# A change to a kernel

A Trainium2 kernel in Tile for eight cores. Each change is traced through the code before it is run; then its result is given, and at the end why.

## The inputs

From the reference program:

~~~python
D_MODEL = 1024
BATCH = 1
SEQ = 256
DEPTH = 2
CHUNK = 64
Q_BLOCK = 128
EPS = 1e-6
A_HEADS = 8
A_NOPE = 64
A_ROPE = 32
A_VDIM = 64
A_QLORA = 256
A_KVLORA = 128
ROPE_THETA = 10000.0
B_HEADS = 4
B_DIM = 64
POOL_WINDOWS = (2, 4, 8, 16)
POOL_CH = 64
A_WIDTH = A_HEADS * A_VDIM
B_WIDTH = B_HEADS * B_DIM
C_WIDTH = len(POOL_WINDOWS) * POOL_CH
D_MIX = A_WIDTH + B_WIDTH + C_WIDTH
A_IN = A_QLORA + A_KVLORA + A_ROPE
B_IN = 3 * B_WIDTH
D_IN = A_IN + B_IN + C_WIDTH
N_GROUPS = 4
EXPERTS_PER_GROUP = 8
TOP_K_INNER = 2
D_EXPERT = 256
kernel_name = 'hybrid_mla_stickbreak_pool_hmoe'
_drawn_inputs = setup_float32
def setup_float32(seed: int = 0) -> dict:
    key = jax.random.key(0)
    ks = jax.random.split(key, 20)
    L, D = DEPTH, D_MODEL
    def nrm(k, shape, fan_in):
        return jax.random.normal(k, shape, jnp.float32) * (fan_in ** -0.5)
    def gain(k, shape):
        return 1.0 + 0.02 * jax.random.normal(k, shape, jnp.float32)
    return {
        'x': jax.random.normal(ks[0], (BATCH, SEQ, D), jnp.float32),
        'norm1_g': gain(ks[1], (L, D)),
        'w_in': nrm(ks[2], (L, D, D_IN), D),
        'q_norm_g': gain(ks[3], (L, A_QLORA)),
        'w_uq': nrm(ks[4], (L, A_QLORA, A_HEADS * (A_NOPE + A_ROPE)), A_QLORA),
        'kv_norm_g': gain(ks[5], (L, A_KVLORA)),
        'w_ukv': nrm(ks[6], (L, A_KVLORA, A_HEADS * (A_NOPE + A_VDIM)), A_KVLORA),
        'pool_w': nrm(ks[7], (L, len(POOL_WINDOWS), POOL_CH, POOL_CH), POOL_CH),
        'pool_scale': gain(ks[8], (L, C_WIDTH)),
        'w_out': nrm(ks[9], (L, D_MIX, D), D_MIX),
        'norm2_g': gain(ks[10], (L, D)),
        'w_group': nrm(ks[11], (L, D, N_GROUPS), D),
        'b_group': 0.01 * jax.random.normal(ks[12], (L, N_GROUPS), jnp.float32),
        'w_expert': nrm(ks[13], (L, D, N_GROUPS * EXPERTS_PER_GROUP), D),
        'b_expert': 0.01 * jax.random.normal(ks[14], (L, N_GROUPS * EXPERTS_PER_GROUP), jnp.float32),
        'w_gate': nrm(ks[15], (L, N_GROUPS, EXPERTS_PER_GROUP, D, D_EXPERT), D),
        'w_up': nrm(ks[16], (L, N_GROUPS, EXPERTS_PER_GROUP, D, D_EXPERT), D),
        'w_down': nrm(ks[17], (L, N_GROUPS, EXPERTS_PER_GROUP, D_EXPERT, D), D_EXPERT),
        'final_g': gain(ks[18], (D,)),
    }
def setup_float32(seed=0):
    import zlib
    import numpy as np
    out = dict(_drawn_inputs(seed))
    spreads = {}
    factors = {'q_norm_g': 8.0, 'kv_norm_g': 2.823, 'b_group': 3.026, 'final_g': 8.481, 'b_expert': 3.218}
    for name, (base, spread) in spreads.items():
        noise = np.random.default_rng([zlib.crc32(name.encode()), seed]).standard_normal(out[name].shape)
        drawn = base * np.exp(spread * noise) if base else spread * noise
        out[name] = __import__('jax').numpy.asarray(drawn.astype(out[name].dtype))
    for name, factor in factors.items():
        out[name] = (out[name] * factor).astype(out[name].dtype)
    return out
def setup_inputs():
    return {k: jnp.asarray(v).astype(jnp.bfloat16) for k, v in setup_float32(0).items()}
~~~

## The kernel

This version passes the check below. Parts that the changes do not touch are left out, as marked.

~~~python
import numpy as np
import concourse.bass as bass
from concourse import mybir
BF = mybir.dt.bfloat16
F16 = mybir.dt.float16
F32 = mybir.dt.float32
U16 = mybir.dt.uint16
ALU = mybir.AluOpType
ACT = mybir.ActivationFunctionType
AX = mybir.AxisListType
ALLC = ("core_a", "core_b", "hbm")
G8 = [list(range(8))]
# ... lines 13 to 28 left out
for _n, _w in (("ident", 128), ("nident", 128), ("ident_big", 128), ("mneg", 128), ("lneg", 128), ("neg8", 128),
               ("utri", 128), ("ones", 128), ("iota1", 32)):
# ... lines 31 to 33 left out
def _consts():
# ... lines 35 to 41 left out
    put("ident_big", BIG * (p == c))
    put("mneg", -BIG * (p >= c))
# ... lines 44 to 46 left out
    put("ones", 1.0)
# ... lines 48 to 50 left out
    for g, w in enumerate((2, 4, 8, 16)):
# ... lines 52 to 72 left out
def kernel(tc, ins, outs):
    nc = tc.nc
    a16, es_np, wm_np, f32_np, mk_np = _consts()
    cc_d = nc.inline_tensor(np.concatenate([a16.view(np.uint16), f32_np.view(np.uint16)], 1), name="cc")
# ... lines 77 to 80 left out
    idb_d = nc.inline_tensor(np.eye(128).astype(ml_dtypes.bfloat16), name="idb")
# ... lines 82 to 84 left out
    with tc.sbuf_pool(name="cst", bufs=1) as cp, tc.sbuf_pool(name="wk", bufs=1) as wk, tc.sbuf_pool(name="wp", bufs=6) as wp, \
            tc.psum_pool(name="psa", bufs=5) as ppa, tc.psum_pool(name="psb", bufs=3) as ppb, \
            tc.manual_schedule(engines={mybir.EngineType.PE, mybir.EngineType.Activation, mybir.EngineType.DVE, mybir.EngineType.SP}):
        def ps(shape=(128, 512), dt=F32):
            return ppa.tile(list(shape), dt, tag="psa", name="psa")
        def psB(shape=(128, 512), dt=F32):
# ... lines 91 to 96 stand in the diff
        c16 = cct[:, 0:C16_W].bitcast(F16)
        cf = cct[:, C16_W:C16_W + 520].bitcast(F32)
        es = cp.tile([32, 1024], F16, name="es")
# ... lines 100 to 115 stand in the diff
        epst = {}
        for key, v in (("1", EPS), ("k", EPS * EPS), ("q", 96 * EPS * EPS), ("1024", 1024 * EPS)):
            epst[key] = cp.tile([128, 1], F32, name=f"eps{key}")
            nc.gpsimd.memset(epst[key][:], v)
        def keep_warm(n, after=None):
            pw_ = psB()
# ... lines 122 to 131 stand in the diff
        wr = [cp.tile([128, 36], BF, name=f"wr{l}") for l in range(2)]
        wrf = [cp.tile([128, 36], F32, name=f"wrf{l}") for l in range(2)]
        pw = [cp.tile([64, 32], BF, name=f"pw{l}") for l in range(2)]
        bias = cp.tile([128, 2, 36], BF, name="bias")
        wgu = [[None] * 4 for l in range(2)]
        wd = [cp.tile([128, 4, 2, 1024], BF, name=f"wd{l}") for l in range(2)]
        gbc = cp.tile([128, 128], BF, name="gbc")
        wmt = cp.tile([128, 384], F16, name="wmt")
        qk = [cp.tile([98, 2, 256], (F32, F16)[l], name=f"qk{l}") for l in range(2)]
        bulk = []
        def bdma(o, i):
            d = nc.sync.dma_start(out=o, in_=i)
            n = len(bulk)
            if n >= 4:
                tc.add_manual_dep(d.ins, bulk[n - 4].name, SYNC, reason="bulk pacing")
            bulk.append(d.ins)
        def gate(n, behind):
# ... lines 149 to 159 stand in the diff
                         (wA[l][:, :, 512:576], w[:, :, bass.ds(hb * 64 + 672, 64)]),
                         (wA[l][:, :, 576:608], w[:, :, bass.ds(pid * 32 + 928, 32)]),
                         (wA[l][:, :, 608:672], w[:, :, bass.ds(hb * 64 + 1184, 64)])):
                if l == 0:
                    nc.sync.dma_start(out=a, in_=b)
                else:
                    bdma(a, b)
        def load_small(l, eng):
            eng.dma_start(out=wuq[l][:, :, 0:96], in_=ins["w_uq"][l].rearrange("(k p) c -> p k c", p=128))
            eng.dma_start(out=wukv[l][:], in_=ins["w_ukv"][l])
        def swaps(l):
            e = (nc.gpsimd, nc.vector)[l]
            e.tensor_copy(wA[l][:, :, 416:432], wA[l][:, :, 400:416])
            e.tensor_copy(wA[l][:, :, 432:448], wA[l][:, :, 384:400])
            e.tensor_copy(wuq[l][:, :, 96:112], wuq[l][:, :, 80:96])
            e.tensor_copy(wuq[l][:, :, 112:128], wuq[l][:, :, 64:80])
        def load_small2(l, eng, eng2):
            nc.sync.dma_start(out=pw[l][:], in_=ins["pool_w"][l, bass.ds(hb, 1), :, bass.ds((pid % 2) * 32, 32)].rearrange("a c d -> (a c) d"))
            o = ins["w_out"][l]
# ... lines 179 to 181 left out
            eng2.dma_start(out=wr[l][:, 0:32], in_=ins["w_expert"][l])
            eng2.dma_start(out=wr[l][:, 32:36], in_=ins["w_group"][l])
        def load_moe(l):
            for e in range(4):
                wgu[l][e] = wp.tile([128, 8, 512], BF, tag="wgu", name=f"wgu{l}{e}")
                for hh in range(2):
                    ks = slice(hh * 4, hh * 4 + 4)
                    bdma(wgu[l][e][:, ks, 0:256], ins["w_gate"][l, 0, e].rearrange("(k p) f -> p k f", p=128)[:, ks])
                    bdma(wgu[l][e][:, ks, 256:512], ins["w_up"][l, 0, e].rearrange("(k p) f -> p k f", p=128)[:, ks])
            for e in range(4):
                for f in range(2):
                    bdma(wd[l][:, e, f], ins["w_down"][l, 0, e, f * 128:f * 128 + 128, :])
        R_G2, R_GQ, R_GK, R_FIN, R_PS = 0, 16, 20, 22, 30
        pq_ = nc.gpsimd.dma_start
        pq_(out=rowsq[0:4, :], in_=ins["q_norm_g"].rearrange("l (k p) -> (l k) p", p=128))
        pq_(out=rowsq[4:6, :], in_=ins["kv_norm_g"].rearrange("l (k p) -> (l k) p", p=128))
        pq_(out=qk[0][96:98], in_=mk_d[:, :, :])
        pq_(out=rows2[0:16, :], in_=ins["norm2_g"].rearrange("l (k p) -> (l k) p", p=128))
        pq_(out=rows2[30:32, 0:32], in_=ins["pool_scale"][:, :])
# ... lines 201 to 204 left out
        nc.sync.dma_start(out=wmt[:], in_=wm_d[bass.ds(hb, 1)].rearrange("a p c -> (a p) c"))
        load_small2(0, nc.sync, nc.gpsimd)
        nc.sync.dma_start(out=xsl[:], in_=x[0, :, bass.ds(nc.sync.snap(pid * 128), 128)].rearrange("(t p) d -> p t d", p=128))
        pq_(out=bias[:, :, 0:32], in_=ins["b_expert"][:, :].unsqueeze(0).broadcast_to([128, 2, 32]))
        pq_(out=bias[:, :, 32:36], in_=ins["b_group"][:, :].unsqueeze(0).broadcast_to([128, 2, 4]))
# ... lines 210 to 215 left out
        nc.sync.dma_start(out=gbc[:], in_=ins["final_g"][bass.ds(nc.sync.snap(pid * 128), 128)].unsqueeze(0).broadcast_to([128, 128]))
        load_moe(1)
        def C(n, rows=128):
            return c16[0:rows, C16[n][0]:C16[n][1]]
        gp = ps((128, 1024), BF)
        nc.tensor.transpose(gp[:, 0:16], rows1[:], idb[0:16, 0:16])
        g1c = cp.tile([128, 16], F32, name="g1c")
        nc.vector.tensor_copy(g1c[:], gp[:, 0:16])
        def act(o, i, f, **kw):
            return nc.scalar.activation(o, i, f, **kw)
        def rsq(o, i, key, scale=1.0, n=128):
            act(o, i, ACT.Ln, bias=epst[key][0:n, :], scale=scale)
            return act(o, o, ACT.Exp, scale=-0.5)
        xg = cp.tile([128, 8, 256], F16, name="xg0")
        x_all = cp.tile([128, 8, 2, 128], F16, name="x_all")
# ... lines 231 to 252 stand in the diff
        gsl = cp.tile([128, 4], F32, name="gsl")
        def prep_gains():
            gp2 = psB((128, 1024), BF)
            nc.tensor.transpose(gp2[:, 0:32], rows2[:], idb[0:32, 0:32])
            nc.vector.tensor_copy(gcol[:], gp2[:, 0:32])
        def prep_late(l):
            if l == 0:
                nc.vector.tensor_scalar_mul(g2x[:], gcol[:, R_G2:R_G2 + 16], 32.0)
                nc.vector.tensor_copy(gsl[:, 0:1], g1c[:, bass.ds(pid_v + 8, 1)])
                nc.vector.tensor_copy(gsl[:, 1:2], gcol[:, bass.ds(pid_v + R_G2, 1)])
                nc.vector.tensor_copy(gsl[:, 2:3], gcol[:, bass.ds(pid_v + (R_G2 + 8), 1)])
            nc.vector.tensor_scalar(wrf[l][:], wr[l][:], gsl[:, 1 + l:2 + l], 32.0, ALU.mult, ALU.mult)
# ... lines 265 to 271 stand in the diff
        lg_all = cp.tile([128, 8, 74], F32, name="lg_all")
        rec = cp.tile([128, 8, 128], F16, name="rec")
        va = cp.tile([128, 2, 128], F16, name="va")
        nc.gpsimd.memset(va[:], 1.0)
        def gather(dst, src, pat, how="repeat"):
            with tc.collective(replica_groups=G8, shared_outs=[dst], sems=1) as cc:
                (recv,) = cc.sems
                inc = cc.remote_dma_broadcast_einops(dst, src, remote_sem=recv, **{how: pat})
                cc.wait_inc(recv, inc, acquire=[dst])
        ones1 = onesf[:, 0:1]
# ... lines 282 to 288 stand in the diff
            dge = wk.tile([128, 2, 128], BF, name="dge")
            dgef = dge[:].rearrange("p t c -> p (t c)")
            rbc = wk.tile([128, 256], F32, name="rbc")
            rt_tok = wk.tile([128, 2], F32, name="rt_tok")
            csr = wk.tile([64, 256], F32, name="csr")
            def norms():
                for t in range(2):
                    nc.vector.tensor_scalar_mul(dg[:, t, :], idb[:], ssq[:, t:t + 1])
                nc.gpsimd.tensor_copy(dge[:], dg[:])
                pr_ = psB()
                nc.tensor.matmul(pr_[:, 0:256], onesf[:], dg[:].rearrange("p t c -> p (t c)"), start=True, stop=True)
                rsq(rbc[:], pr_[:, 0:256], "1", scale=1.0 / 1024)
                nc.gpsimd.tensor_tensor(csr[:], cf[0:64, 0:256], rbc[0:64, :], ALU.mult)
                rsq(rt_tok[:], ssq[:], "1", scale=1.0 / 1024)
            def proj(c0, parts, p=None):
                p = ps() if p is None else p
                n = 8 * len(parts)
                i = 0
                for xx in parts:
                    for k in range(8):
# ... lines 309 to 386 stand in the diff
            nc.tensor.matmul(sc[:, 128:384], qTl[:, 128:256], kTl[:, 0:256], start=True, stop=True)
            sT = ps()
            nc.tensor.matmul(sT[:, 0:256], kTl[:, 0:128], qTl[:, 0:256], start=True, stop=False, skip_group_check=True)
            nc.tensor.matmul(sT[:, 256:384], kTl[:, 128:256], qTl[:, 128:256], start=False, stop=False, skip_group_check=True)
            ez = wk.tile([128, 384], F32, name="ez")
            lz = wk.tile([128, 384], F32, name="lz")
            sp = wk.tile([128, 384], F16, name="sp")
            az = wk.tile([128, 384], F16, name="az")
            act(ez[:], z[:, 0:384], ACT.Exp, scale=0.125)
            nc.vector.tensor_scalar_min(ez[:], ez[:], float(2.0 ** 60))
            act(lz[:], ez[:], ACT.Ln, bias=1.0)
            mx = wk.tile([128, 2], F32, name="mx")
            dgm = wk.tile([128, 2, 128], BF, name="dgm")
            for t in range(2):
                a, b = ((0, 128), (128, 384))[t]
# ... lines 402 to 429 stand in the diff
            nc.tensor.matmul(z[:, 128:256], C("neg8"), sp[:, 256:384], start=False, stop=True, skip_group_check=True)
            act(az[:], z[:, 0:384], ACT.Exp, scale=0.125)
            pd = psB()
            nc.tensor.matmul(pd[0:64, 0:256], vu[:, 0, 32:96], wmt[:, 0:256], start=True, stop=False)
            nc.tensor.matmul(pd[0:64, 128:256], vu[:, 1, 32:96], wmt[:, 256:384], start=False, stop=True)
            dT = wk.tile([64, 256], F16, name="dT")
            nc.vector.tensor_copy(dT[:], pd[0:64, 0:256])
            mixed = wk.tile([128, 256], F16, name="mixed")
            pya = ps()
            nc.tensor.matmul(pya[:, 0:256], va[:, 0, :], pT[:, 0:256], start=True, stop=False)
            nc.tensor.matmul(pya[:, 128:256], va[:, 1, :], pT[:, 256:384], start=False, stop=True)
            if l == 0:
                prep_gains()
            pyc = psB()
            nc.tensor.matmul(pyc[0:32, 0:256], pw[l][:], dT[:], start=True, stop=True)
            pyb = psB()
            nc.tensor.matmul(pyb[0:32, 0:256], vu[:, 0, 0:32], az[:, 0:256], start=True, stop=False)
            last = nc.tensor.matmul(pyb[0:32, 128:256], vu[:, 1, 0:32], az[:, 256:384], start=False, stop=True)
            keep_warm(8, last)
            den = wk.tile([64, 256], F32, name="den")
            act(den[:], pya[64:128, 0:256], ACT.Ln)
            act(den[:], den[:], ACT.Exp, scale=-1.0)
            nc.vector.tensor_tensor(mixed[0:64, :], pya[0:64, 0:256], den[:], ALU.mult)
            nc.vector.tensor_scalar_mul(mixed[96:128, :], pyc[0:32, 0:256], gcol[0:32, R_PS + l:R_PS + l + 1])
            nc.vector.tensor_copy(mixed[64:96, :], pyb[0:32, 0:256])
            gather(every[:], mixed[:], "R p f -> S p R f")
            if l == 0:
                tpx = ps((128, 1024), BF)
                for t in range(2):
                    nc.tensor.transpose(tpx[:, t * 128:t * 128 + 128], xsl[:, t, :], idb[:])
                nc.vector.tensor_copy(xres[0][:], tpx[:, 0:256])
                nc.scalar.copy(xr16[0][:], tpx[:, 0:256])
            prep_late(l)
            pT2 = ps()
# ... lines 464 to 468 left out
            nc.vector.tensor_tensor(xn[:], pT2[:, 0:256], xcur[:], ALU.add)
            sqx = wk.tile([128, 256], BF, name="sqx")
            act(sqx[:], xn[:], ACT.Square)
            plg = ps()
# ... lines 473 to 478 left out
            gather(lg_all[:], lgs[:], "R p f -> S p R f")
            pK = psB()
            for t in range(2):
                for r in range(8):
                    nc.tensor.matmul(pK[:, t * 128:t * 128 + 128], every[:, r, t * 128:t * 128 + 128], wo[l][:, r, :], start=(r == 0), stop=False)
                last = nc.tensor.matmul(pK[:, t * 128:t * 128 + 128], xr16[l][:, t * 128:t * 128 + 128], C("ident"), start=False, stop=True)
            keep_warm(14, last)
            xk = wk.tile([128, 2, 128], F16, name="xk")
            nc.scalar.copy(xk[:].rearrange("p t d -> p (t d)"), pK[:, 0:256])
            gather(x_all[:].rearrange("p r t d -> p r (t d)"), xk[:].rearrange("p t d -> p (t d)"), "R p f -> S p R f")
            ls = wk.tile([128, 2, 37], F32, name="ls")
            rt = wk.tile([128, 2], F32, name="rt")
            m = nc.vector.tensor_reduce(rt[:], lg_all[:, :, 36:74:37].rearrange("p r c -> p c r"), AX.X, ALU.add)
            if l == 0:
                gate(20, m)
            rsq(rt[:], rt[:], "1024")
            nc.vector.tensor_reduce(ls[:].rearrange("p t c -> p (t c)"), lg_all[:].rearrange("p r c -> p c r"), AX.X, ALU.add)
# ... lines 496 to 500 left out
            for t in range(2):
                nc.vector.scalar_tensor_tensor(lg[:, t, :], ls[:, t, 0:36], rt[:, t:t + 1], bias[:, l, :], ALU.mult, ALU.add)
            nc.vector.tensor_reduce(gm[:], lg[:, :, 32:36], AX.X, ALU.max)
            for t in range(2):
                nc.vector.tensor_scalar(pen[:, t, :], lg[:, t, 32:36], gm[:, t:t + 1], -1e30, ALU.is_lt, ALU.mult)
            nc.vector.tensor_tensor(elm[:].rearrange("p t (g e) -> p t g e", g=4), lg[:, :, 0:32].rearrange("p t (g e) -> p t g e", g=4),
                                    pen[:].unsqueeze(3).broadcast_to([128, 2, 4, 8]), ALU.add)
            for t in range(2):
                nc.vector.max(top[:, t, :], elm[:, t, :])
            sel = wk.tile([128, 2, 32], F16, name="sel")
            nc.vector.tensor_tensor(sel[:], elm[:], top[:, :, 1:2].broadcast_to([128, 2, 32]), ALU.is_ge)
# ... lines 512 to 514 left out
            nc.tensor.matmul(pc[:, 32:64], C("ones"), sel[:, 0, :], start=False, stop=True)
# ... lines 516 to 532 left out
            tl = nc.scalar.preload_act_table_set("silu_and_others")
            ts = wk.tile([128, 8, 128], F16, name="ts")
            for h in range(2):
# ... lines 536 to 542 left out
                if h == 0:
                    nc.vector.tensor_tensor(ts[:, 0:4, :], pg[:].rearrange("p (r s) -> p r s", r=4),
                                            gs4.unsqueeze(2).broadcast_to([128, 4, 128]), ALU.mult)
                else:
                    for rr in range(4):
                        act(ts[:, 4 + rr, :], pg[:, rr * 128:rr * 128 + 128], ACT.Copy, scale=gs4[:, rr:rr + 1])
            wsum = wk.tile([128, 2], F32, name="wsum")
            nc.vector.scalar_tensor_tensor(wsum[:], e2[:], 1.0, gs[:], ALU.add, ALU.mult)
            nc.vector.reciprocal(wsum[:], wsum[:])
            cmb = wk.tile([128, 2, 32], F32, name="cmb")
            for t in range(2):
                nc.vector.scalar_tensor_tensor(cmb[:, t, :], ee[:, t, :], wsum[:, t:t + 1], sel[:, t, :], ALU.mult, ALU.mult)
            slr = wk.tile([128, 2, 6], BF, name="slr")
            for t in range(2):
                nc.vector.tensor_copy(slr[:, t, 2:6], cmb[:, t, bass.ds(pid_v * 4, 4)])
            nc.vector.tensor_copy(slr[:, :, 0], rt[:])
            nc.vector.tensor_tensor(slr[:, :, 1], rt[:], slr[:, :, 0], ALU.subtract)
            psl = psB()
            for t in range(2):
                nc.tensor.matmul(psl[:, 0:6], P[:, t].rearrange("p e s -> p (e s)"), slr[:, t, :], start=(t == 0), stop=(t == 1))
            pgu = ps()
            for k in range(8):
                for e in range(4):
                    last_gu = nc.tensor.matmul(pgu[32 * e:32 * e + 32, :], ts[:, k, 32 * e:32 * e + 32], wgu[l][e][:, k, :], start=(k == 0), stop=(k == 7),
                                     tile_position=(0, 32 * e))
            rslot = wk.tile([128, 2], F32, name="rslot")
            nc.vector.tensor_copy(rslot[:, 1:2], psl[:, 0:1])
            nc.vector.tensor_tensor(rslot[:, 0:1], rslot[:, 1:2], psl[:, 1:2], ALU.add)
            cslot = wk.tile([128, 1], F32, name="cslot")
            for e in range(4):
                nc.vector.tensor_tensor(cslot[32 * e:32 * e + 32, :], rslot[32 * e:32 * e + 32, 0:1], psl[32 * e:32 * e + 32, 2 + e:3 + e], ALU.mult)
            pp2 = psB((128, 1024), F16)
            for t in range(2):
                tt = nc.tensor.transpose(pp2[0:32, t * 128:t * 128 + 128], pos[:, t, :], C("ident"))
            posT = wk.tile([32, 256], F16, name="posT")
            nc.vector.tensor_copy(posT[:], pp2[0:32, 0:256])
            sil = wk.tile([128, 256], F32, name="sil")
            si = act(sil[:], pgu[:, 0:256], ACT.Silu, scale=rslot[:, 0:1])
            tl = nc.scalar.preload_act_table_set("natural_log_exp_and_others")
            hid = wk.tile([128, 256], F16, name="hid")
            nc.vector.scalar_tensor_tensor(hid[:], pgu[:, 256:512], cslot[:], sil[:], ALU.mult, ALU.mult)
            def scat(r2, after=None):
                pb = psB()
                for rr in range(2):
                    r = 2 * r2 + rr
                    mm = nc.tensor.matmul(pb[:, rr * 256:rr * 256 + 256], es[:, r * 128:r * 128 + 128], posT[:], start=True, stop=True)
                nc.vector.tensor_scalar(PT[:, 2 * r2:2 * r2 + 2, :].rearrange("p r t -> p (r t)"), pb[:], cf[:, 256:257], None, ALU.is_equal)
            scat(0)
            ph = ps((128, 1024), F16)
            for f in range(2):
                nc.tensor.transpose(ph[:, f * 128:f * 128 + 128], hid[:, f * 128:f * 128 + 128], C("ident"))
            hT = wk.tile([128, 2, 128], F16, name="hT")
            nc.vector.tensor_copy(hT[:].rearrange("p f s -> p (f s)"), ph[:, 0:256])
            ysl = wk.tile([128, 8, 128], F16, name="ysl")
            for hh in range(2):
                py = ps()
                for f in range(2):
                    for e in range(4):
                        last_dn = nc.tensor.matmul(py[32 * e:32 * e + 32, :], hT[:, f, 32 * e:32 * e + 32], wd[l][:, e, f, hh * 512:hh * 512 + 512],
                                         start=(f == 0), stop=(f == 1), tile_position=(0, 32 * e))
# ... lines 603 to 605 left out
                else:
                    nc.scalar.copy(dst, py[:])
            gather(rec[:], ysl[:], "R p S f -> S p R f", how="rearrange")
            for r2 in range(1, 4):
                scat(r2, last_dn)
            keep_warm(4, last_dn)
            if l == 0:
                swaps(1)
            pay = wk.tile([128, 256], F16, name="pay")
            s2 = wk.tile([128, 2], F32, name="s2")
            pxx = ps()
            if l == 0:
                for r in range(8):
                    m = nc.tensor.matmul(pxx[:, 0:256], rec[:, r, :], PT[:, r, :], start=(r == 0), stop=(r == 7))
                    if r == 0:
                        gate(38, m)
# ... lines 622 to 628 stand in the diff
                for t in range(2):
# ... lines 630 to 636 stand in the diff
                    for r in range(8):
                        nc.tensor.matmul(pxx[:, t * 128:t * 128 + 128], PT[:, r, t * 128:t * 128 + 128], rec[:, r, :], start=(r == 0), stop=(r == 7))
                xf = wk.tile([128, 256], F32, name="xf")
                for t in range(2):
                    tsl = slice(t * 128, t * 128 + 128)
# ... lines 642 to 649 stand in the diff
                gate(41, m)
            hi = nxt[:]
        rf = wk.tile([128, 2], F32, name="rf")
        rsq(rf[:], ssq[:], "1", scale=1.0 / 1024)
        ob = xt
        for t in range(2):
            src = nxt[:, :, t * 128:t * 128 + 128]
            dst = ob[:, t, :].rearrange("p (r d) -> p r d", r=8)
            if t == 0:
                nc.vector.tensor_scalar_mul(dst, src, rf[:, t:t + 1])
            else:
                act(dst, src, ACT.Copy, scale=rf[:, t:t + 1])
            (nc.sync, nc.scalar)[t].dma_start(out=out[0, t * 128:t * 128 + 128, :], in_=ob[:, t, :])
~~~

## The check

Each version is built for the chip and then run in the instruction-level simulator with its race detector on. The run must end, and the outputs must be finite and agree with the reference within bounds. A version can fail by a data race, a semaphore race, a deadlock, NaN or inf, wrong values, a read of memory that it has not written, or a refusal by the build. The simulator fills memory that was never written with NaN and refuses most reads of bytes that still belong to an earlier tile. Tile gives a tile its slot at its first write; tiles of one tag take their slots in the order in which the code first writes them, while other ready work may be reordered; a deadlock over slots is found when the kernel is built. The race detector takes semaphore waits and drains, with what follows from them, as order. Queue order serves between TensorE's matmuls and transposes, except in the row-tile case below; on another engine it does not order a compute instruction's write after an earlier compute instruction's read, whatever the distance. It also counts as data races, when nothing orders them, two engines on one PSUM bank and 32-partition quadrant, reads included; two matmuls from different row tiles of one tiling mode into one bank and quadrant; and two Pool instructions in which different Q7 cores both read or both write the same 16 partitions, the cores being counted from each operand's start partition. A wait on an engine's compute instruction covers its earlier compute instructions. Most reads of SBUF or PSUM bytes last written under another tensor's name are refused, padding included.

## Change 1, to the kernel above

~~~diff
--- before.py
+++ after.py
@@ -91,6 +91,7 @@
             return ppb.tile(list(shape), dt, tag="psb", name="psb")
         x = ins["x"]
         xt = cp.tile([128, 2, 1024], BF, name="xt")
+        xo = cp.tile([32, 1024], BF, name="xo")
         xsl = cp.tile([128, 2, 128], BF, name="xsl")
         idb = cp.tile([128, 128], BF, name="idb")
         cct = cp.tile([128, C16_W + 520], U16, name="cct")
@@ -100,16 +101,25 @@
         rows1 = cp.tile([16, 128], BF, name="rows1")
         rows2 = cp.tile([32, 128], BF, name="rows2")
         rowsq = cp.tile([8, 128], BF, name="rowsq")
+        wA = [cp.tile([128, 8, 672], BF, name=f"wA{l}") for l in range(2)]
+        pid = nc.sync.partition_id()
+        nc.scalar.dma_start(out=idb[:], in_=idb_d[:, :])
+        nc.scalar.dma_start(out=rows1[:], in_=ins["norm1_g"].rearrange("l (k p) -> (l k) p", p=128))
+        nc.sync.dma_start(out=xo[:], in_=x[0, bass.ds(nc.sync.snap(pid * 32), 32), :])
+        w0 = ins["w_in"][0].rearrange("(k p) c -> p k c", p=128)
+        nc.sync.dma_start(out=wA[0][:, :, 256:416], in_=w0[:, :, 256:416])
+        nc.sync.dma_start(out=wA[0][:, :, 0:256], in_=w0[:, :, 0:256])
         for t in range(2):
             nc.sync.dma_start(out=xt[:, t, :], in_=x[0, t * 128:(t + 1) * 128, :])
-        nc.scalar.dma_start(out=idb[:], in_=idb_d[:, :])
-        nc.scalar.dma_start(out=rows1[:], in_=ins["norm1_g"].rearrange("l (k p) -> (l k) p", p=128))
         nc.scalar.preload_act_table_set("natural_log_exp_and_others")
         warm = cp.tile([128, 512], BF, name="warm")
         nc.vector.memset(warm[:], 0.0)
         onesf = cp.tile([128, 128], F32, name="onesf")
         ec = cp.tile([128, 2, 128], BF, name="ec")
         nc.vector.memset(onesf[:], 1.0)
+        inv1 = cp.tile([128, 2, 128], F32, name="inv1")
+        nc.gpsimd.memset(inv1[:, 0], 1.0 / 128)
+        nc.gpsimd.memset(inv1[:, 1], 1.0 / 256)
         nc.gpsimd.memset(ec[:, 0], EPS * 8 / 1024)
         nc.gpsimd.memset(ec[:, 1], EPS * 16 / 1024)
         nc.gpsimd.memset(rows2[:], 0.0)
@@ -122,10 +132,8 @@
             for i in range(n):
                 m = nc.tensor.matmul(pw_[:], warm[:, 0:128], warm[:], start=True, stop=True)
         keep_warm(7)
-        pid = nc.sync.partition_id()
         pid_v = nc.vector.partition_id()
         hb = nc.sync.snap(pid // 2)
-        wA = [cp.tile([128, 8, 672], BF, name=f"wA{l}") for l in range(2)]
         wuq = [cp.tile([128, 2, 128], BF, name=f"wuq{l}") for l in range(2)]
         wukv = [cp.tile([128, 128], BF, name=f"wukv{l}") for l in range(2)]
         wo = [cp.tile([128, 8, 128], BF, name=f"wo{l}") for l in range(2)]
@@ -149,11 +157,8 @@
             tc.add_manual_dep(bulk[n], behind.ins.name, SYNC, reason="bulk pacing behind an exchange")
         def load_attn(l):
             w = ins["w_in"][l].rearrange("(k p) c -> p k c", p=128)
-            q = nc.sync.dma_start if l == 0 else bdma
-            q(out=wA[l][:, :, 256:416], in_=w[:, :, 256:416]) if l == 0 else q(wA[l][:, :, 256:416], w[:, :, 256:416])
-            if l == 0:
-                nc.sync.dma_start(out=wA[l][:, :, 0:256], in_=w[:, :, 0:256])
-            else:
+            if l == 1:
+                bdma(wA[l][:, :, 256:416], w[:, :, 256:416])
                 bdma(wA[l][:, 0:4, 0:256], w[:, 0:4, 0:256])
                 bdma(wA[l][:, 4:8, 0:256], w[:, 4:8, 0:256])
             for a, b in ((wA[l][:, :, 448:512], w[:, :, bass.ds(hb * 64 + 416, 64)]),
@@ -231,22 +236,24 @@
         nxt = cp.tile([128, 8, 256], F16, name="nxt")
         ssq_all = cp.tile([128, 8, 2], F32, name="ssq_all")
         PT = cp.tile([128, 8, 256], F16, name="PT")
-        xl = x_all[:].rearrange("p r t d -> p r (t d)")
         ssq = wk.tile([128, 2], F32, name="ssq")
         junk = PT[:, 0:4, :].rearrange("p r t -> p (r t)")
-        act(junk, xt[:, 0, :], ACT.Square, accum_out=ssq[:, 0:1])
-        for k2 in range(4):
-            tp = ps((128, 1024), BF)
-            for t in range(2):
+        def load_x():
+            for k2 in range(4):
+                tp = ps((128, 1024), BF)
+                for t in range(2):
+                    for kk in range(2):
+                        k = 2 * k2 + kk
+                        nc.tensor.transpose(tp[:, kk * 256 + t * 128:kk * 256 + t * 128 + 128], xt[:, t, k * 128:(k + 1) * 128], idb[:])
                 for kk in range(2):
                     k = 2 * k2 + kk
-                    nc.tensor.transpose(tp[:, kk * 256 + t * 128:kk * 256 + t * 128 + 128], xt[:, t, k * 128:(k + 1) * 128], idb[:])
-            for kk in range(2):
-                k = 2 * k2 + kk
-                src = tp[:, kk * 256:kk * 256 + 256]
-                act(xg[:, k, :], src, ACT.Copy, scale=g1c[:, k:k + 1])
-                nc.vector.scalar_tensor_tensor(xl[:, k, :], src, g1c[:, k:k + 1], xg[:, k, :], ALU.mult, ALU.subtract)
-        act(junk, xt[:, 1, :], ACT.Square, accum_out=ssq[:, 1:2])
+                    src = tp[:, kk * 256:kk * 256 + 256]
+                    if k2 in (0, 3):
+                        act(xg[:, k, :], src, ACT.Copy, scale=g1c[:, k:k + 1])
+                    else:
+                        nc.vector.tensor_scalar_mul(xg[:, k, :], src, g1c[:, k:k + 1])
+            for t in range(2):
+                act(junk, xt[:, t, :], ACT.Square, accum_out=ssq[:, t:t + 1])
         gcol = cp.tile([128, 32], F32, name="gcol")
         gcq = cp.tile([128, 8], F32, name="gcq")
         g2x = cp.tile([128, 16], F32, name="g2x")
@@ -265,7 +272,8 @@
         def prep_gq():
             gq_p = psB((128, 1024), BF)
             nc.tensor.transpose(gq_p[:, 0:6], rowsq[0:6, :], idb[0:6, 0:6])
-            nc.vector.tensor_copy(gcq[:, 0:6], gq_p[:, 0:6])
+            nc.vector.tensor_scalar_mul(gcq[:, 0:4], gq_p[:, 0:4], 96 ** -0.5)
+            nc.vector.tensor_copy(gcq[:, 4:6], gq_p[:, 4:6])
         xres = [cp.tile([128, 256], F32, name=f"xres{i}") for i in range(2)]
         xr16 = [cp.tile([128, 256], F16, name="xr16")] * 2
         every = cp.tile([128, 8, 256], F16, name="every")
@@ -282,7 +290,9 @@
         onesbb = cp.tile([128, 128], BF, name="onesbb")
         onesb = onesbb[:, 0:1]
         nc.gpsimd.memset(onesbb[:], 1.0)
-        hi, lo = xg, xl
+        hi = xg
+        lat = cp.tile([128, 8, 32], F16, name="lat")
+        lat_all = x_all[:].rearrange("p r t d -> p r (t d)")
         xcur = xres[0]
         for l in range(2):
             dg = wk.tile([128, 2, 128], F32, name="dg")
@@ -309,78 +319,145 @@
                         nc.tensor.matmul(p[:, 0:256], wA[l][:, k, c0:c0 + 128], xx[:, k, :], start=(i == 0), stop=(i == n - 1))
                         i += 1
                 return p
-            both = (hi, lo) if l == 0 else (hi,)
             qkl = qk[l]
             ch = wk.tile([128, 3, 256], F16, name="ch")
-            cl = wk.tile([128, 3, 256], F16, name="cl")
             sq = wk.tile([128, 3, 256], F16, name="sq")
             def latent(p, c):
                 g = gcq[:, 4 + l:5 + l] if c == 2 else gcq[:, 2 * l + c:2 * l + c + 1]
                 nc.vector.tensor_scalar_mul(ch[:, c, :], p[:, 0:256], g)
                 act(sq[:, c, :], p[:, 0:256], ACT.Square, scale=0.25)
-                if l == 0:
-                    nc.vector.scalar_tensor_tensor(cl[:, c, :], p[:, 0:256], g, ch[:, c, :], ALU.mult, ALU.subtract)
-            cparts = (ch, cl) if l == 0 else (ch,)
-            if l == 0:
-                tl = [ps() for _ in range(3)]
-                cols = (256, 0, 128)
+            one = (hi,)
+            if l == 0:
+                xoT = wk.tile([128, 8, 32], F32, name="xoT")
+                xop = wk.tile([128, 2, 8, 32], F16, name="xop")
+                sqo = wk.tile([128, 8, 32], BF, name="sqo")
+                tpo = psB((128, 1024), BF)
                 for k in range(8):
-                    for j in range(3):
-                        nc.tensor.matmul(tl[j][:, 0:256], wA[l][:, k, cols[j]:cols[j] + 128], hi[:, k, :], start=(k == 0), stop=False)
+                    nc.tensor.transpose(tpo[:, k * 32:k * 32 + 32], xo[:, k * 128:k * 128 + 128], idb[0:32, 0:32])
+                tpv = tpo[:, 0:256].rearrange("p (k t) -> p k t", k=8)
+                nc.vector.tensor_tensor(xoT[:], tpv, g1c[:, 0:8].unsqueeze(2).broadcast_to([128, 8, 32]), ALU.mult)
+                act(sqo[:], tpv, ACT.Square)
+                nc.vector.tensor_copy(xop[:, 0], xoT[:])
+                nc.vector.tensor_tensor(xop[:, 1], xoT[:], xop[:, 0], ALU.subtract)
                 prep_gq()
-                for j, c in ((0, 2), (1, 0), (2, 1)):
+                cols = (256, 0, 128, 384)
+                pl = psB()
+                for j in range(4):
                     for k in range(8):
-                        nc.tensor.matmul(tl[j][:, 0:256], wA[l][:, k, cols[j]:cols[j] + 128], lo[:, k, :], start=False, stop=(k == 7))
-                    if j == 1:
-                        norms()
-                    latent(tl[j], c)
+                        nc.tensor.matmul(pl[:, j * 64:j * 64 + 64], wA[l][:, k, cols[j]:cols[j] + 128], xop[:, :, k, :], start=(k == 0), stop=(k == 7))
+                px = psB()
+                for k in range(8):
+                    nc.tensor.matmul(px[:, 0:32], onesbb[:], sqo[:, k, :], start=(k == 0), stop=(k == 7))
+                r1 = wk.tile([128, 32], F32, name="r1")
+                rsq(r1[:], px[:, 0:32], "1", scale=1.0 / 1024)
+                load_x()
+                plv = pl[:, 0:256].rearrange("p (j h t) -> p j h t", j=4, h=2)
+                ca = wk.tile([128, 4, 32], F32, name="ca")
+                cb = wk.tile([128, 4, 32], F32, name="cb")
+                nc.vector.tensor_copy(ca[:], plv[:, :, 0, :])
+                nc.vector.tensor_tensor(ca[:], plv[:, :, 1, :], ca[:], ALU.add)
+                nc.vector.tensor_tensor(ca[:], ca[:], r1[:].unsqueeze(1).broadcast_to([128, 4, 32]), ALU.mult)
+                nc.vector.tensor_tensor(cb[:], ca[:], ca[:], ALU.mult)
+                pr2 = psB()
+                nc.tensor.matmul(pr2[:, 0:32], inv1[:, 0], cb[:, 0, :], start=True, stop=True)
+                nc.tensor.matmul(pr2[:, 32:64], inv1[:, 1], cb[:, 1, :], start=True, stop=False)
+                nc.tensor.matmul(pr2[:, 32:64], inv1[:, 1], cb[:, 2, :], start=False, stop=True)
+                kr_t = wk.tile([64, 32], F32, name="kr_t")
+                nc.vector.tensor_tensor(kr_t[:], ca[0:64, 3, :], cf[0:64, bass.ds(nc.vector.snap(pid_v * 32), 32)], ALU.mult)
+                kr_f = wk.tile([32, 32], F32, name="kr_f")
+                nc.vector.tensor_tensor(kr_f[:], kr_t[0:32, :], kr_t[32:64, :], ALU.add)
+                nc.vector.tensor_copy(lat[0:32, 6, :], kr_f[:])
+                nc.vector.tensor_tensor(lat[0:32, 7, :], kr_f[:], lat[0:32, 6, :], ALU.subtract)
+                r2 = wk.tile([128, 2, 32], F32, name="r2")
+                rsq(r2[:].rearrange("p j t -> p (j t)"), pr2[:, 0:64], "1")
+                nc.vector.tensor_tensor(ca[:, 1:3, :], ca[:, 1:3, :], gcq[:, 0:2].unsqueeze(2).broadcast_to([128, 2, 32]), ALU.mult)
+                nc.vector.tensor_scalar_mul(ca[:, 0, :], ca[:, 0, :], gcq[:, 4:5])
+                nc.vector.tensor_tensor(ca[:, 0, :], ca[:, 0, :], r2[:, 0, :], ALU.mult)
+                nc.vector.tensor_tensor(ca[:, 1:3, :], ca[:, 1:3, :], r2[:, 1:2, :].broadcast_to([128, 2, 32]), ALU.mult)
+                nc.vector.tensor_copy(lat[:, 0:3, :], ca[:, 0:3, :])
+                nc.vector.tensor_tensor(lat[:, 3:6, :], ca[:, 0:3, :], lat[:, 0:3, :], ALU.subtract)
+                gather(lat_all, lat[:].rearrange("p j t -> p (j t)"), "R p f -> S p R f")
+                norms()
             else:
-                p = proj(256, both)
+                p = proj(256, one)
                 norms()
                 latent(p, 2)
-                p = proj(0, both)
+                p = proj(0, one)
                 latent(p, 0)
-                p = proj(128, both)
+                p = proj(128, one)
                 latent(p, 1)
-            np_ = len(cparts)
-            pkb = ps()
-            nc.tensor.matmul(pkb[0:64, 0:256], C("ones")[:, 0:64], sq[:, 2, :], start=True, stop=False)
-            nc.tensor.matmul(pkb[0:64, 0:256], ec[:, 0, 0:64], dgef, start=False, stop=True)
-            pk = psB()
-            for i, cc_ in enumerate(cparts):
-                nc.tensor.matmul(pk[0:64, 0:256], wukv[l][:, 0:64], cc_[:, 2, :], start=(i == 0), stop=(i == np_ - 1))
-            rkb = wk.tile([64, 256], F32, name="rkb")
-            rsq(rkb[:], pkb[0:64, 0:256], "k", scale=0.125, n=64)
-            nc.vector.tensor_tensor(qkl[0:64, 1, :], pk[0:64, 0:256], rkb[:], ALU.mult)
-            p4 = proj(384, both)
             bqk = wk.tile([128, 2, 256], F16, name="bqk")
-            tmpk = wk.tile([64, 256], F32, name="tmpk")
-            nc.vector.tensor_tensor(bqk[64:128, 0, :], p4[64:128, 0:256], rbc[64:128, :], ALU.mult)
-            nc.vector.tensor_tensor(tmpk[:], p4[0:64, 0:256], csr[:], ALU.mult)
-            nc.vector.tensor_tensor(qkl[64:96, 1, :], tmpk[0:32, :], tmpk[32:64, :], ALU.add)
-            pqb = ps()
-            for c in range(2):
-                nc.tensor.matmul(pqb[:, 0:256], C("ones"), sq[:, c, :], start=(c == 0), stop=False)
-            nc.tensor.matmul(pqb[:, 0:256], ec[:, 1, :], dgef, start=False, stop=True)
-            pq = ps()
-            for c in range(2):
-                for i, cc_ in enumerate(cparts):
-                    nc.tensor.matmul(pq[:, 0:256], wuq[l][:, c, :], cc_[:, c, :], start=(c == 0 and i == 0), stop=(c == 1 and i == np_ - 1))
-            rqb = wk.tile([128, 256], F32, name="rqb")
-            rsq(rqb[:], pqb[:, 0:256], "q", scale=6.0)
-            tmpq = wk.tile([128, 256], F32, name="tmpq")
+            z = psB()
+            def stick_scores():
+                nc.tensor.matmul(z[:, 0:256], bqk[64:128, 1, 0:128], bqk[64:128, 0, 0:256], start=True, stop=False, skip_group_check=True)
+                nc.tensor.matmul(z[:, 256:384], bqk[64:128, 1, 128:256], bqk[64:128, 0, 128:256], start=False, stop=False, skip_group_check=True)
+                nc.tensor.matmul(z[:, 0:128], C("ident_big"), C("mneg"), start=False, stop=False, skip_group_check=True)
+                nc.tensor.matmul(z[:, 256:384], C("ident_big"), C("mneg"), start=False, stop=True, skip_group_check=True)
+            vu = wk.tile([128, 2, 96], F16, name="vu")
+            def proj_vu():
+                pvu = psB()
+                for t in range(2):
+                    for k in range(8):
+                        nc.tensor.matmul(pvu[:, t * 96:t * 96 + 96], hi[:, k, t * 128:t * 128 + 128], wA[l][:, k, 576:672],
+                                         start=(k == 0), stop=(k == 7))
+                for t in range(2):
+                    act(vu[:, t, :], pvu[:, t * 96:t * 96 + 96], ACT.Copy, scale=rt_tok[:, t:t + 1])
             csq = wk.tile([128, 256], F32, name="csq")
-            nc.vector.tensor_tensor(csq[64:128, :], cf[64:128, 0:256], pq[64:128, 0:256], ALU.mult)
-            nc.vector.tensor_tensor(qkl[0:64, 0, :], pq[0:64, 0:256], rqb[0:64, :], ALU.mult)
-            nc.vector.tensor_tensor(tmpq[64:128, :], csq[64:128, :], rqb[64:128, :], ALU.mult)
-            nc.vector.tensor_tensor(qkl[64:96, 0, :], tmpq[64:96, :], tmpq[96:128, :], ALU.add)
-            p5 = proj(512, (hi,), psB())
-            nc.vector.tensor_tensor(bqk[64:128, 1, :], p5[0:64, 0:256], rbc[0:64, :], ALU.mult)
-            z = psB()
-            nc.tensor.matmul(z[:, 0:256], bqk[64:128, 1, 0:128], bqk[64:128, 0, 0:256], start=True, stop=False, skip_group_check=True)
-            nc.tensor.matmul(z[:, 256:384], bqk[64:128, 1, 128:256], bqk[64:128, 0, 128:256], start=False, stop=False, skip_group_check=True)
-            nc.tensor.matmul(z[:, 0:128], C("ident_big"), C("mneg"), start=False, stop=False, skip_group_check=True)
-            nc.tensor.matmul(z[:, 256:384], C("ident_big"), C("mneg"), start=False, stop=True, skip_group_check=True)
+            if l == 0:
+                p4 = proj(384, one)
+                nc.vector.tensor_tensor(bqk[64:128, 0, :], p4[64:128, 0:256], rbc[64:128, :], ALU.mult)
+                p5 = proj(512, one)
+                nc.vector.tensor_tensor(bqk[64:128, 1, :], p5[0:64, 0:256], rbc[0:64, :], ALU.mult)
+                stick_scores()
+                proj_vu()
+                la = lat_all.rearrange("p r (j t) -> p r j t", j=8)
+                pq = ps()
+                for i, (c, j) in enumerate(((0, 1), (1, 2), (0, 4), (1, 5))):
+                    nc.tensor.matmul(pq[:, 0:256], wuq[l][:, c, :], la[:, :, j, :], start=(i == 0), stop=(i == 3))
+                pk = ps()
+                for j in range(2):
+                    nc.tensor.matmul(pk[0:64, 0:256], wukv[l][:, 0:64], la[:, :, 3 * j, :], start=(j == 0), stop=(j == 1))
+                pv = ps()
+                for t in range(2):
+                    for e in range(4):
+                        nc.tensor.matmul(pv[32 * e:32 * e + 32, t * 64:t * 64 + 64], la[:, 4 * t + e, 0, :], wukv[l][:, 64:128], start=True, stop=True,
+                                         tile_position=(0, 32 * e))
+                nc.vector.tensor_tensor(qkl[64:96, 1, :].rearrange("p (r t) -> p r t", r=8), la[0:32, :, 6, :], la[0:32, :, 7, :], ALU.add)
+                nc.vector.tensor_tensor(csq[64:128, :], pq[64:128, 0:256], cf[64:128, 0:256], ALU.mult)
+                nc.scalar.copy(qkl[0:64, 1, :], pk[0:64, 0:256])
+                nc.vector.tensor_tensor(qkl[64:96, 0, :], csq[64:96, :], csq[96:128, :], ALU.add)
+                nc.scalar.copy(qkl[0:64, 0, :], pq[0:64, 0:256])
+            else:
+                pkb = ps()
+                nc.tensor.matmul(pkb[0:64, 0:256], C("ones")[:, 0:64], sq[:, 2, :], start=True, stop=False)
+                nc.tensor.matmul(pkb[0:64, 0:256], ec[:, 0, 0:64], dgef, start=False, stop=True)
+                pk = psB()
+                nc.tensor.matmul(pk[0:64, 0:256], wukv[l][:, 0:64], ch[:, 2, :], start=True, stop=True)
+                rkb = wk.tile([64, 256], F32, name="rkb")
+                rsq(rkb[:], pkb[0:64, 0:256], "k", scale=0.125, n=64)
+                nc.vector.tensor_tensor(qkl[0:64, 1, :], pk[0:64, 0:256], rkb[:], ALU.mult)
+                p4 = proj(384, one)
+                tmpk = wk.tile([64, 256], F32, name="tmpk")
+                nc.vector.tensor_tensor(bqk[64:128, 0, :], p4[64:128, 0:256], rbc[64:128, :], ALU.mult)
+                nc.vector.tensor_tensor(tmpk[:], p4[0:64, 0:256], csr[:], ALU.mult)
+                nc.vector.tensor_tensor(qkl[64:96, 1, :], tmpk[0:32, :], tmpk[32:64, :], ALU.add)
+                pqb = ps()
+                for c in range(2):
+                    nc.tensor.matmul(pqb[:, 0:256], C("ones"), sq[:, c, :], start=(c == 0), stop=False)
+                nc.tensor.matmul(pqb[:, 0:256], ec[:, 1, :], dgef, start=False, stop=True)
+                pq = ps()
+                for c in range(2):
+                    nc.tensor.matmul(pq[:, 0:256], wuq[l][:, c, :], ch[:, c, :], start=(c == 0), stop=(c == 1))
+                rqb = wk.tile([128, 256], F32, name="rqb")
+                rsq(rqb[:], pqb[:, 0:256], "k", scale=0.0625)
+                tmpq = wk.tile([128, 256], F32, name="tmpq")
+                nc.vector.tensor_tensor(csq[64:128, :], cf[64:128, 0:256], pq[64:128, 0:256], ALU.mult)
+                nc.vector.tensor_tensor(qkl[0:64, 0, :], pq[0:64, 0:256], rqb[0:64, :], ALU.mult)
+                nc.vector.tensor_tensor(tmpq[64:128, :], csq[64:128, :], rqb[64:128, :], ALU.mult)
+                nc.vector.tensor_tensor(qkl[64:96, 0, :], tmpq[64:96, :], tmpq[96:128, :], ALU.add)
+                p5 = proj(512, one, psB())
+                nc.vector.tensor_tensor(bqk[64:128, 1, :], p5[0:64, 0:256], rbc[0:64, :], ALU.mult)
+                stick_scores()
             qTl, kTl = qkl[:, 0, :], qkl[:, 1, :]
             sc = ps()
             nc.tensor.matmul(sc[:, 0:128], qTl[:, 0:128], kTl[:, 0:128], start=True, stop=True)
@@ -402,28 +479,23 @@
                 nc.vector.tensor_reduce(mx[:, t:t + 1], sc[:, a:b], AX.X, ALU.max)
                 nc.vector.tensor_scalar_mul(dgm[:, t, :], C("nident"), mx[:, t:t + 1])
             dgmf = dgm[:].rearrange("p t c -> p (t c)")
-            pv = ps()
-            for t in range(2):
-                nc.tensor.matmul(pv[:, 128 + t:129 + t], sq[:, 2, t * 128:t * 128 + 128], C("ones")[:, 0:1], start=True, stop=False)
-                nc.tensor.matmul(pv[:, 128 + t:129 + t], dge[:, t, :], ec[:, 0, 0:1], start=False, stop=True)
-                for i, cc_ in enumerate(cparts):
-                    nc.tensor.matmul(pv[:, t * 64:t * 64 + 64], cc_[:, 2, t * 128:t * 128 + 128], wukv[l][:, 64:128], start=(i == 0), stop=(i == np_ - 1))
-            rk = wk.tile([128, 2], F32, name="rk")
-            rsq(rk[:], pv[:, 128:130], "k", scale=0.125)
-            vu = wk.tile([128, 2, 96], F16, name="vu")
-            pvu = psB()
-            for t in range(2):
-                for k in range(8):
-                    nc.tensor.matmul(pvu[:, t * 96:t * 96 + 96], hi[:, k, t * 128:t * 128 + 128], wA[l][:, k, 576:672],
-                                     start=(k == 0), stop=(k == 7))
-            for t in range(2):
-                nc.vector.tensor_scalar_mul(va[:, t, 0:64], pv[:, t * 64:t * 64 + 64], rk[:, t:t + 1])
+            if l == 0:
+                nc.vector.tensor_copy(va[:, :, 0:64], pv[:, 0:128].rearrange("p (t d) -> p t d", t=2))
+            else:
+                pv = ps()
+                for t in range(2):
+                    nc.tensor.matmul(pv[:, 128 + t:129 + t], sq[:, 2, t * 128:t * 128 + 128], C("ones")[:, 0:1], start=True, stop=False)
+                    nc.tensor.matmul(pv[:, 128 + t:129 + t], dge[:, t, :], ec[:, 0, 0:1], start=False, stop=True)
+                    nc.tensor.matmul(pv[:, t * 64:t * 64 + 64], ch[:, 2, t * 128:t * 128 + 128], wukv[l][:, 64:128], start=True, stop=True)
+                rk = wk.tile([128, 2], F32, name="rk")
+                rsq(rk[:], pv[:, 128:130], "k", scale=0.125)
+                proj_vu()
+                for t in range(2):
+                    nc.vector.tensor_scalar_mul(va[:, t, 0:64], pv[:, t * 64:t * 64 + 64], rk[:, t:t + 1])
             nc.tensor.matmul(sT[:, 0:256], onesbb[:], dgmf, start=False, stop=False, skip_group_check=True)
             nc.tensor.matmul(sT[:, 256:384], onesbb[:], dgmf[:, 128:256], start=False, stop=True, skip_group_check=True)
             pT = wk.tile([128, 384], F16, name="pT")
             act(pT[:], sT[:, 0:384], ACT.Exp)
-            for t in range(2):
-                act(vu[:, t, :], pvu[:, t * 96:t * 96 + 96], ACT.Copy, scale=rt_tok[:, t:t + 1])
             nc.vector.scalar_tensor_tensor(sp[:], z[:, 0:384], 0.125, lz[:], ALU.mult, ALU.max)
             nc.tensor.matmul(z[:, 0:256], C("lneg"), sp[:, 0:256], start=False, stop=False, skip_group_check=True)
             nc.tensor.matmul(z[:, 256:384], C("lneg"), sp[:, 256:384], start=False, stop=False, skip_group_check=True)
@@ -622,7 +694,6 @@
                 xm = xres[0]
                 nc.vector.tensor_tensor(xm[:], pxx[:, 0:256], xn[:], ALU.add)
                 nc.vector.tensor_scalar_mul(pay[:], xm[:], gsl[:, 0:1])
-                gather(nxt[:], pay[:], "R p f -> S p R f")
                 sqy = wk.tile([128, 256], BF, name="sqy")
                 act(sqy[:], xm[:], ACT.Square)
                 pq2 = ps()
@@ -630,7 +701,6 @@
                     nc.tensor.matmul(pq2[:, t:t + 1], sqy[:, t * 128:t * 128 + 128], onesb, start=True, stop=True)
                 nc.vector.tensor_copy(s2[:], pq2[:, 0:2])
                 nc.scalar.copy(xr16[1][:], xm[:])
-                keep_warm(7)
                 xcur = xm
             else:
                 for t in range(2):
@@ -642,8 +712,14 @@
                     nc.vector.tensor_tensor(xf[:, tsl], pxx[:, tsl], xk[:, t, :], ALU.add)
                     nc.vector.tensor_tensor(pay[:, tsl], xf[:, tsl], gbc[:], ALU.mult)
                     act(junk[:, 0:128], xf[:, tsl], ACT.Square, accum_out=s2[:, t:t + 1])
-                gather(nxt[:], pay[:], "R p f -> S p R f")
-            gather(ssq_all[:], s2[:], "R p f -> S p R f")
+            with tc.collective(replica_groups=G8, shared_outs=[nxt[:], ssq_all[:]], sems=2) as cc:
+                c1, c2 = cc.sems
+                i1 = cc.remote_dma_broadcast_einops(nxt[:], pay[:], remote_sem=c1, repeat="R p f -> S p R f")
+                i2 = cc.remote_dma_broadcast_einops(ssq_all[:], s2[:], remote_sem=c2, repeat="R p f -> S p R f")
+                cc.wait_inc(c1, i1, acquire=[nxt[:]])
+                cc.wait_inc(c2, i2, acquire=[ssq_all[:]])
+            if l == 0:
+                keep_warm(7)
             ssq = wk.tile([128, 2], F32, name="ssq")
             m = nc.vector.tensor_reduce(ssq[:], ssq_all[:].rearrange("p r t -> p t r"), AX.X, ALU.add)
             if l == 0:
~~~

### Trace

1. The diff, hunk by hunk.
 - Setup: adds `xo` [32,1024] BF; moves `wA`, `pid` and the `idb`/`rows1` loads up; loads `xo` rows pid*32..+32 and `wA[0]` columns 0:416 first; adds `inv1` [128,2,128] F32 with two Pool memsets.
 - `load_attn`: columns 0:416 only for l == 1.
 - x transposes go into `load_x()`; the low part `xl` goes; `x_all` loses its local writer.
 - `prep_gq`: q gains now carry 96^-0.5.
 - `lat` [128,8,32] F16 is added; `lat_all` is `x_all` flattened.
 - Layer 0 latents: computed on 32 tokens per core (`xoT`, `xop`, `sqo`, `ca`, `cb`, `r1`, `r2`, `kr_t`, `kr_f`; psB `tpo`, `pl`, `px`, `pr2`), exchanged by `gather(lat_all, lat)`, then consumed by `pq`, `pk`, `pv` (psa).
 - Layer 1: the old path with one part; `rqb` uses key "k", scale 0.0625.
 - `pv`/`vu`/`va`: split by layer.
 - Final exchanges: one collective with two outputs and two semaphores.

2. Moved names. Is `pid` used before it exists? `pid = nc.sync.partition_id()` now precedes `nc.sync.snap(pid * 32)`, and `hb` still follows it. `wA` is made before its first DMA. `wA[0][:, :, 256:416]` and `0:256` are written under the same tile name; columns 448:672 remain in the `load_attn` loop. Columns 416:448 come from `swaps`, whose layer 0 call is in lines left out. The last `xo` window is pid 7, rows 224:256, inside 256.

3. `load_x`. For k2 = 0 the transposes fill tp columns 0:512; k2 = 3 covers k = 6, 7. Every `xg[:, k, :]` has one writer, ACT for k2 0 and 3, DVE for 1 and 2. `junk` is written by two Squares on ACT; Tile tracks that overlap. `ssq` is full before `norms()`, which is called later. Closed.

4. The own-token products. `tpo` receives 8 transposes of [32,128] into 32 columns each, 256 columns in all, in one bank. `xoT` takes one PSUM input, and `xop[:, 0]`, `xop[:, 1]` are both fully written. `pl` receives j*64..+64 for j = 0..3, rhs [128,2,32], 64 columns. Does `start` for j = 1 destroy group 0? The Trainium skill's PSUM page says `first_mm` clears bits over the bank and not data; group 0 has already ended, so its sum stays. In `pr2`, columns 0:32 end before 32:64 start; the same line closes it.

5. PSUM operands on DVE. Two PSUM inputs would be wrong on silicon, the second being read as zeros. The code writes `tensor_copy(ca[:], plv[:, :, 0, :])`, then adds `plv[:, :, 1, :]` to `ca`: one PSUM operand each. The window `pid_v * 32` into `cf` ends at most at 256 of 260.

6. Scales. `inv1[:, 0]` = 1/128 serves j = 0 (kv), `inv1[:, 1]` = 1/256 sums j = 1 and 2. `rsq` gives 1/sqrt(mean + EPS). In layer 1 the old form was 1/sqrt(6S + 96 EPS²); the new one is 96^-0.5 / sqrt(S/16 + EPS²), the same number, with 96^-0.5 now in `gcq`. The values agree.

7. Who writes `lat` before it is sent? The tile is `lat = cp.tile([128, 8, 32], F16, name="lat")`. The writers are:
 - `nc.vector.tensor_copy(lat[:, 0:3, :], ca[:, 0:3, :])`: 128 partitions, j = 0, 1, 2.
 - `tensor_tensor(lat[:, 3:6, :], ...)`: 128 partitions, j = 3, 4, 5.
 - `tensor_copy(lat[0:32, 6, :], kr_f[:])`: partitions 0..31, j = 6.
 - `tensor_tensor(lat[0:32, 7, :], ...)`: partitions 0..31, j = 7.
 Partitions 32..127 at j = 6 and 7 have no writer: 96 partitions × 64 elements × 2 bytes = 12,288 bytes.
 Is there a memset elsewhere? The new memsets are on `inv1` only; the lines around the creation set `onesbb` and alias `lat_all`. `lat` is new, so no older left-out line can name it. `va`, by contrast, has `memset(va[:], 1.0)`, and `rows2` has a memset for its missing rows.

8. Who reads those bytes? `gather(lat_all, lat[:].rearrange("p j t -> p (j t)"), "R p f -> S p R f")` takes all 128 partitions and all 256 columns as source. The first and only trip, on every core, reads `lat[32:128, 6:8, :]`. `cp` has one buffer per name and these bytes have no earlier write under `lat`; they are never-written memory. The compute consumers use only `la[0:32, :, 6, :]` and `la[0:32, :, 7, :]`, so NaN would not reach a matmul: `pq` uses j = 1, 2, 4, 5, `pk` uses 0 and 3, `pv` uses 0. The source read itself is nevertheless a read of unwritten memory, which the check names.

9. The other exchange sources. `mixed` is written on 0:64, 64:96, 96:128; `pay` and `s2` are full. None shares the gap, so this is peculiar to `lat`.

10. Reuse of `x_all`. It receives `lat_all` and later the `xk` exchange in layer 0. Each is a collective with `x_all` as its `shared_outs`, and the readers of `la` come between them in program order. The language gives collectives ready signals that peers wait for. No unordered access is visible.

11. psa slots, layer 0, five buffers: p4, p5, pq, pk, pv, then sc and sT. p4 and p5 are read into `bqk` before sc is written, so sc and sT find slots. `pv` lives until the `va` copy, which follows the sc reduction and needs no later slot. `pya` can take the slot of pq or pk.
 psB, three buffers: tpo, gq_p, pl, px, pr2, pr_, z, pvu. Each earlier one has its readers written before the slot is needed; z stays until `az`, leaving two for pvu, pd. No cycle.

12. `pv` column tiles: four matmuls for each t at `tile_position=(0, 32 * e)` into quadrant e, all of row tile 0. Block 4t+e gives tokens 128t+32e onward, matching the output partitions. No row-tile conflict. DVE reads pq[64:128] while ACT reads pq[0:64]: different quadrants, and Tile orders a same-bank pair anyway.

13. Last collective: `c1` and `c2` are distinct and each is waited with its own increment before `nxt` and `ssq_all` are acquired. No increment can serve the other wait.

14. Space: growth is a few KiB, partly offset by dropping `cl`; the total cannot be formed.

15. Weighing. Values, slots and semaphores close. The one fault is certain on every schedule: the first layer 0 exchange sends partitions 32..127 of slots 6 and 7 of `lat`, which nothing has written. The forecast is a failure by a read of unwritten memory at that gather. The residual doubt is that the copied padding is never used in arithmetic, so a simulator lenient towards DMA sources would let it pass.

Verdict before the run: it reads memory that it has not written, or goes out of bounds (chance of passing: 14 in 100).

### Result

The version read memory that it had not written, or went out of bounds.

~~~text
concourse.bass_interp.WorkerFailure: Worker process crashed during simulation: 1 (exit code 1), 6 (exit code 1), 7 (exit code 1)
Worker 1 raised RuntimeError: Attempt to read data for sbuf tensor lat_304 (id: 71) accessed memory that's partially uninitialized
(The other workers' errors are in this exception's `raised`, and on stderr.)
~~~

## Trying a fix

Steps 7 and 8 found this: `lat_304` in the message is the tile `lat`, and the "partially uninitialized" read is the layer 0 gather's source. The repair must write partitions 32 to 127 of slots 6 and 7 before the send; a memset at the tile's creation does so.

~~~diff
--- before.py
+++ after.py
@@ -293,4 +293,5 @@
         hi = xg
         lat = cp.tile([128, 8, 32], F16, name="lat")
+        nc.gpsimd.memset(lat[:, 6:8, :], 0.0)
         lat_all = x_all[:].rearrange("p r t d -> p r (t d)")
         xcur = xres[0]
~~~

The memset covers slots 6 and 7 on all 128 partitions, and the vector copies cover slots 0 to 5, so the source is fully written. Tile makes the writes of `kr_f` and its remainder on partitions 0 to 31 wait for the Pool memset. No tile or space is added. The risk that remains is a second fault in the code after the exchange, such as the reuse of `x_all`, the slots or the new last collective. Chance of passing: 80 in 100.

The patched version passed the check.

The run confirms that the refused read came from the unwritten part of slots 6 and 7 and that no second fault shows in the simulator; the patched version was not run on a chip. The patch removes the refused read, but it changes no value that the printed consumers use, so it only quiets the check. It adds one Pool memset, for which the writes of `lat[0:32, 6, :]` and `lat[0:32, 7, :]` wait. The "must" holds only while the gather sends all of `lat`; sending slots 6 and 7 separately from partitions 0 to 31 would also avoid the unwritten bytes, though that was not run.

## Why change 1 failed

The rule comes from the stated check: most reads of SBUF bytes that were never written are refused, and the source of a `repeat` exchange such as this gather counts as such a read even where no arithmetic uses the bytes. Before the change there was no `lat`, and `x_all` was filled by a local writer, so these lines sent no padding.

On a chip the padding would only carry stale bytes. The consumers take slots 6 and 7 on partitions 0 to 31 alone, so the printed code shows an objection of the checker only; no chip run shows it.

The trace in hindsight. Steps 7 and 8 decided it, by listing the writers of `lat` against the full-tile source of the gather; the count of 12,288 bytes holds. The result settles the doubt left in step 15: the simulator does refuse unwritten bytes in the source of this `repeat` exchange, even when no arithmetic uses them.

Step 9 says "None shares the gap" after naming `mixed`, `pay` and `s2`; `xk` is visibly filled, but `lgs` and part of `ysl` are written in left-out lines, so that claim covers less than it says. The patched version supports it only in the simulator. Steps 2 and 14 also left open the layer 0 `swaps` call and the space total; the pass closes both for the check.

To carry over. When a change packs slots of unequal partition height into one tile and sends the whole tile in an exchange, list the writers of every partition of every slot, padding included, before that send.
